# A change to a kernel

A Trainium2 kernel in raw Bass. Each change is traced through the code before it is run; then its result is given, and at the end why.

## The inputs

From the reference program:

~~~python
D_MODEL = 1024
BATCH = 1
SEQ = 512
DEPTH = 2
GRID_W = 64
CTX_LEN = 256
N_MIXERS = 3
DN_ALPHA = (2 * DEPTH) ** 0.25
DN_BETA = (8 * DEPTH) ** -0.25
LN_EPS = 1e-5
RK_HEAD = 64
RK_HEADS = D_MODEL // RK_HEAD
RK_DECAY_LORA = 64
RK_ICLR_LORA = 64
RK_GATE_LORA = 128
RK_DECAY_SCALE = math.exp(-0.5)
RK_GN_EPS = 64e-5
POOL_WINDOWS = (2, 4, 8, 16)
POOL_GROUP = D_MODEL // len(POOL_WINDOWS)
GDN_HEAD = 128
GDN_HEADS = D_MODEL // GDN_HEAD
GDN_CONV = 4
GDN_CHUNK = 64
GDN_NORM_EPS = 1e-6
GDN_IN = 4 * D_MODEL + 4 * GDN_HEADS
D_FF = 2816
N_EXPERTS = 8
TOP_K = 2
D_FF_EXPERT = 1408
N_RWKV_LAYERS = len(range(0, DEPTH, N_MIXERS))
N_POOL_LAYERS = len(range(1, DEPTH, N_MIXERS))
N_GDN_LAYERS = len(range(2, DEPTH, N_MIXERS))
N_DENSE_LAYERS = len(range(0, DEPTH, 2))
N_MOE_LAYERS = len(range(1, DEPTH, 2))
DEPTH_2 = 1
HEAD_DIM = 64
MIX_WIDTH = D_MODEL
WIDTH_A = MIX_WIDTH // 2
WIDTH_B = MIX_WIDTH - WIDTH_A
N_HEADS_A = WIDTH_A // HEAD_DIM
CONV_WIDTH = 3
def setup_inputs(seed=0):
    out = dict(first_inputs(seed))
    for name, value in second_inputs(seed + 1).items():
        if name != "x":
            out[name + "_2"] = value
    return out
def setup_inputs(seed=0):
    import zlib
    import numpy as np
    out = dict(_drawn_inputs(seed))
    spreads = {}
    factors = {'ctx': 5.675,
     'c_ctx': 5.844,
     'rk_w1': 3.408,
     'rk_w2': 3.507,
     'rk_k_k': 6.218,
     'rk_lnx_g': 3.09,
     'rk_lnx_b': 8.0,
     'moe_router_b': 5.662,
     'norm1_g_2': 3.198,
     'q_norm_a_2': 8.0,
     'k_norm_a_2': 8.0,
     'q_norm_b_2': 8.0,
     'k_norm_b_2': 8.0,
     'lambda_q1_2': 3.799,
     'lambda_k1_2': 3.555,
     'lambda_q2_2': 4.277,
     'lambda_k2_2': 3.64,
     'conv_b_2': 5.056}
    for name, (base, spread) in spreads.items():
        noise = np.random.default_rng([zlib.crc32(name.encode()), seed]).standard_normal(out[name].shape)
        drawn = base * np.exp(spread * noise) if base else spread * noise
        out[name] = jnp.asarray(drawn.astype(out[name].dtype))
    for name, factor in factors.items():
        out[name] = (out[name] * factor).astype(out[name].dtype)
    return out
~~~

## The kernel

This version passes the check below. Parts that the changes do not touch are left out, as marked.

~~~python
from contextlib import ExitStack
import numpy as np
from concourse import mybir
from concourse.bass import AP, IndirectOffsetOnAxis, ds
F32 = mybir.dt.float32
I32 = mybir.dt.int32
F32R = mybir.dt.float32r
ALU = mybir.AluOpType
ACT = mybir.ActivationFunctionType
AX = mybir.AxisListType.X
P = 128
D = 1024
KT = D // P
# ... lines 14 to 19 left out
FT = FF // P
NE = 8
FE = 1408
ET = FE // P
TT = SEQ // P
# ... lines 25 to 27 left out
ALPHA = float((2 * 2) ** 0.25)
# ... lines 29 to 59 left out
    def __init__(self, sem, names, first=0):
        self.sem, self.names, self.next, self.first = sem, list(names), 0, first
        assert len(set(self.names)) == len(self.names)
    def at(self, name, it=0):
        return it * len(self.names) + self.names.index(name) + (1 + self.first)
# ... lines 65 to 68 left out
    def did(self, name):
        assert self.names[self.next % len(self.names)] == name, (name, self.names[self.next % len(self.names)])
        self.next += 1
        return self.sem, 1
# ... lines 73 to 95 left out
class Split:
# ... lines 97 to 104 left out
    def rest(self, dve, s, trip):
        dve.wait_ge(self.ring.rounded[s], self.ring.splits[s] + trip + 1)
        w = self.ring.buf[s][:, 0:self.width]
        self.nc.vector.tensor_tensor(self.lo[s], w, self.hi[s].bitcast(F32), ALU.subtract).then_inc(self.ring.split[s], 1)
# ... lines 109 to 131 left out
class Stream:
    EARLY, HALF = 9, FT // 2
    def __init__(self, kernel, ctx, name, up=FT):
        self.nc, self.ring, self.name, self.UP = kernel.nc, kernel.ring, name, up
        self.hi, self.lo = ([ctx.enter_context(self.nc.sbuf_tensor(f"sb_{q}_{name}{i}", [P, 2 * KT * P], F32R)) for i in range(2)]
                            for q in ("hi", "lo"))
        self.w_hi, self.w_lo, self.half, self.x_hi, self.x_lo = (
            kernel.sem(f"{name}_{q}") for q in ("weights_leading", "weights_rest", "half_used", "hidden_leading", "hidden_rest"))
# ... lines 140 to 146 left out
        n, at, width = self.where(item)
        before = item - 2
# ... lines 149 to 156 left out
    def rest(self, dve, item):
        n, at, width = self.where(item)
        dve.wait_ge(self.w_hi, item + 1)
        self.nc.vector.tensor_tensor(self.lo[item % 2][:, 0:width], self.ring.buf[n % SLOTS][:, at:at + width],
                                     self.hi[item % 2][:, 0:width].bitcast(F32), ALU.subtract).then_inc(self.w_lo, 1)
    def up(self, pe, ps, n, hi, lo, entered=None):
# ... lines 163 to 198 left out
class Entry:
    def __init__(self, kernel, ctx, name, src, own, gamma, beta, layer, scale, shift, SQ, R, H, HH=None, HL=None):
        self.k, self.nc, self.src, self.own, self.SQ, self.R, self.H, self.HH, self.HL = kernel, kernel.nc, src, own, SQ, R, H, HH, HL
# ... lines 202 to 210 left out
        self.dve_m = kernel.marks(name + "_dve", (["s01", "s23", "s03"] + [f"c{k}" for k in range(KT)] if center else
                                                  ["q7", "q6", "s67", "q5", "s57"]) + ["by"] + ["scaled"] * center + ["plus", "rec"]
                                  + [x for k in range(KT + 2) for x in [f"n{k}"] * (k < KT) + [f"h{k - 2}"] * (k >= 2 and k % 2 == 0)]
                                   * (HH is not None))
# ... lines 215 to 218 left out
    def tensor(self, pe, idle=None):
        ps, src, SQ, mean = self.k.ps, self.src, self.SQ, self.k.con("mean")
        if self.center:
            for x, part in enumerate((src[:, 6, :], src[:, 7, :], SQ[:, 2, :], SQ[:, 0, :])):
                if x == 2:
                    pe.wait_ge(self.pool_m.sem, self.pool_m.at("s45"))
                if x == 3:
                    pe.wait_ge(self.dve_m.sem, self.dve_m.at("s03"))
                last = pe.matmul(ps[:, 6, :], mean, part, start=(x == 0), stop=(x == 3))
            last.then_inc(*self.pe_m.did("mean"))
        for k in self.squares:
            pe.wait_ge(self.act_m.sem, self.act_m.at(f"q{k}"))
            last = self.k.quarter_sums(pe, SQ[:, k, :], k == 0, k == KT - 1)
            self.k.keep_warm(pe, 0, 1, P)
        if not self.center:
            pe.wait_ge(self.dve_m.sem, self.dve_m.at("s57"))
            last = self.k.quarter_sums(pe, SQ[:, 7, :], False, True)
        last.then_inc(*self.pe_m.did("var"))
        self.k.keep_warm(pe, 0, 2)
        pe.wait_ge(self.dve_m.sem, self.dve_m.at("rec"))
        self.k.quarter_spread(pe, self.R).then_inc(*self.pe_m.did("wide"))
        self.k.keep_warm(pe, 0, idle or 5)
    def scalar_sums(self, act, weights):
        S, dve_m, act_m = self.nc.scalar, self.dve_m, self.act_m
# ... lines 243 to 251 left out
    def scalar(self, act, weights, ahead=None):
        S, dve_m, act_m = self.nc.scalar, self.dve_m, self.act_m
# ... lines 254 to 268 left out
        V, SQ, R, src, own, dve_m, act_m, ps = (self.nc.vector, self.SQ, self.R, self.src, self.own, self.dve_m, self.act_m, self.k.ps)
# ... lines 270 to 297 left out
    def vector(self, dve, weights):
        V, src, own, dve_m, act_m = self.nc.vector, self.src, self.own, self.dve_m, self.act_m
        self.vector_sums(dve, weights)
        def whole(k):
            if k % 2:
                dve.wait_ge(act_m.sem, act_m.at(f"h{k}"))
            else:
                dve.wait_ge(self.k.s_hi, self.k.parted + k + 1)
                V.tensor_scalar(self.H[:, k, :], own[:, k, :], self.cols[:, 0, k:k + 1], self.cols[:, 1, k:k + 1], ALU.mult,
                                ALU.add).then_inc(*dve_m.did(f"h{k}"))
                dve.wait_ge(dve_m.sem, dve_m.at(f"h{k}"))
            V.tensor_tensor(self.HL[:, k, :], self.H[:, k, :], self.HH[:, k, :].bitcast(F32), ALU.subtract).then_inc(self.k.s_lo, 1)
        for k in range(KT + 2):
            if k < KT:
                V.tensor_tensor(self.k.quarters(own[:, k, :]), self.k.quarters(src[:, k, :]), self.k.factor(), ALU.mult).then_inc(*dve_m.did(f"n{k}"))
            if k >= 2:
                whole(k - 2)
class Norm:
    def __init__(self, kernel, src, gamma, beta, layer, scale, shift, SQ, R):
        self.k, self.nc, self.src, self.gamma, self.beta, self.SQ, self.R = kernel, kernel.nc, src, gamma, beta, SQ, R
        self.layer, self.scale, self.shift = layer, scale, shift
        tiles = range(KT)
        self.pe_m, self.act_m, self.dve_m, self.pool_m = (Marks(sem, names, at) for sem, names, at in zip(kernel.norm_sems, (
            ["mean", "var", "wide"], [f"q{k}" for k in tiles] + ["root"] + [f"x{k}" for k in tiles],
            ["s01", "s23", "s03"] + [f"c{k}" for k in tiles] + ["rec"] + [f"n{k}" for k in tiles] + [f"h{k}" for k in tiles],
            ["s45"]), kernel.normed))
# ... lines 324 to 327 left out
    def tensor(self, pe, idle):
        ps, src, SQ, mean = self.k.ps, self.src, self.SQ, self.k.con("mean")
        for x, part in enumerate((src[:, 6, :], src[:, 7, :], SQ[:, 2, :], SQ[:, 0, :])):
            if x == 2:
                pe.wait_ge(self.pool_m.sem, self.pool_m.at("s45"))
            if x == 3:
                pe.wait_ge(self.dve_m.sem, self.dve_m.at("s03"))
            last = pe.matmul(ps[:, 6, :], mean, part, start=(x == 0), stop=(x == 3))
        last.then_inc(*self.pe_m.did("mean"))
        for k in range(KT):
            pe.wait_ge(self.act_m.sem, self.act_m.at(f"q{k}"))
            last = self.k.quarter_sums(pe, SQ[:, k, :], k == 0, k == KT - 1)
            self.k.keep_warm(pe, 0, 1, P)
        last.then_inc(*self.pe_m.did("var"))
        self.k.keep_warm(pe, 0, 2)
        pe.wait_ge(self.dve_m.sem, self.dve_m.at("rec"))
        self.k.quarter_spread(pe, self.R).then_inc(*self.pe_m.did("wide"))
        self.k.keep_warm(pe, 0, idle)
    def scalar(self, act, weights):
        S, src, dve_m, act_m = self.nc.scalar, self.src, self.dve_m, self.act_m
# ... lines 348 to 356 stand in the diff
                         scale=self.gamma[:, k:k + 1]).then_inc(*act_m.did(f"x{k}"))
    def vector(self, dve, weights):
        V, src, SQ, R, ps, dve_m, act_m = self.nc.vector, self.src, self.SQ, self.R, self.k.ps, self.dve_m, self.act_m
        for a, b in ((0, 1), (2, 3)):
            V.tensor_tensor(SQ[:, a // 2, :], src[:, a, :], src[:, b, :], ALU.add).then_inc(*dve_m.did(f"s{a}{b}"))
        dve.wait_ge(dve_m.sem, dve_m.at("s23"))
        V.tensor_tensor(SQ[:, 0, :], SQ[:, 0, :], SQ[:, 1, :], ALU.add).then_inc(*dve_m.did("s03"))
        dve.wait_ge(self.pe_m.sem, self.pe_m.at("mean"))
        for k in range(KT):
            V.tensor_tensor(src[:, k, :], src[:, k, :], ps[:, 6, :], ALU.subtract).then_inc(*dve_m.did(f"c{k}"))
        weights()
        dve.wait_ge(act_m.sem, act_m.at("root"))
        V.reciprocal(R[:, 0:P], R[:, 0:P]).then_inc(*dve_m.did("rec"))
        dve.wait_ge(self.pe_m.sem, self.pe_m.at("wide"))
        for k in range(KT):
            V.tensor_tensor(self.k.quarters(src[:, k, :]), self.k.quarters(src[:, k, :]), self.k.factor(), ALU.mult).then_inc(*dve_m.did(f"n{k}"))
        mod = self.k.mod
        for k in range(KT):
            dve.wait_ge(act_m.sem, act_m.at(f"x{k}"))
            V.tensor_scalar(self.k.H[:, k, :], self.k.X[:, k, :], mod[:, self.layer, self.scale + k, 0:1],
                            mod[:, self.layer, self.shift + k, 0:1], ALU.mult, ALU.add).then_inc(*dve_m.did(f"h{k}"))
# ... lines 378 to 394 left out
def project(pe, ring, ps, n, m_tiles, k_tiles, moving, width=BANK, between=None):
# ... lines 396 to 405 left out
class Kernel:
# ... lines 407 to 410 left out
    def sb(self, ctx, name, *shape):
        return ctx.enter_context(self.nc.sbuf_tensor("sb_" + name, [P, *shape], F32))
    def right(self, ctx, name):
        return ctx.enter_context(self.nc.sbuf_tensor("sb_" + name, [P, KT, SEQ], F32, side="right"))
    def before(self, name, *shape):
        with self.nc.sbuf_tensor(f"sb_{name}", [P, *shape], F32) as early:
            pass
        return early
    def shared(self, ctx, name, *shape):
        with self.nc.sbuf_tensor(f"sb_{name}", [P, *shape], F32) as whole:
            pass
        return whole, ctx.enter_context(self.nc.sbuf_tensor(f"sb_{name}_rest", [P, *shape], F32R))
    def marks(self, name, names, first=0):
        return Marks(self.sem(name), names, first)
    def sem(self, name):
        sem = self.nc.alloc_semaphore(name=name)
        self.held.append(sem)
        return sem
# ... lines 429 to 435 left out
    def con(self, name, i=0, n=P):
        a = CONST[name][0] + i
        return self.cst[:, a:a + n] if a < KEPT else self.masks[:, a - KEPT:a - KEPT + n]
    def keep_warm(self, pe, bank, products, width=BANK):
        for _ in range(products):
            pe.matmul(self.ps[:, bank, 0:width], self.con("ones"), self.cst[:, 0:width], start=True, stop=True)
# ... lines 442 to 462 left out
            self.mod = self.sb(ctx, "mod", 3, 48, 2)
            self.tiny = self.sb(ctx, "tiny", 8)
            self.cs = self.sb(ctx, "c_silu", 3, KT, 2)
            self.ps = ctx.enter_context(nc.psum_tensor("ps", [P, 8, BANK], F32))
# ... lines 467 to 486 left out
    def rwkv(self):
        YG = xr = self.B0
        with ExitStack() as mix:
# ... lines 490 to 493 left out
            with ExitStack() as parts:
                XKL, XVL, XVH, SPARE = (parts.enter_context(self.nc.sbuf_tensor(f"sb_{n}", [P, KT, TOK], F32R))
# ... lines 496 to 502 left out
    def opening(self, h, xx, xk, xv, xr, TW, TA, TG, s_wr, KV1, s_kst, XKL, XVL, XVH, SPARE):
        nc, A, ring, ps, mod = self.nc, self.A, self.ring, self.ps, self.mod
        S, V, G = nc.scalar, nc.vector, nc.gpsimd
# ... lines 506 to 509 left out
        s_in = [self.sem(f"open_w_in{i}") for i in range(NADA)]
        s_x, s_lw, s_hd, s_ha = self.sem("x_in"), self.sem("lora_in"), self.sem("h_dve"), self.sem("h_act")
        s_shd, s_shp = self.sem("shift_dve"), self.sem("shift_pool")
        dve_m = self.marks("mix_dve", [f"{q}{k}" for q in ("xa",) for k in range(KT)] + ["xg"]
                           + [f"{q}{k}" for q in ("xk", "xv") for k in range(KT)] + ["xr"])
# ... lines 515 to 527 left out
        with ExitStack() as st:
# ... lines 529 to 531 left out
            XH, XL, whole = (XKH, XVH), (XKL, XVL), (xk, xv)
# ... lines 533 to 545 left out
            with nc.Block() as block:
# ... lines 547 to 659 left out
                def _(act):
# ... lines 661 to 678 left out
                    def weights(c):
                        act.wait_ge(s_in[c], 32)
                        if c >= 3:
                            act.wait_ge(s_kd, c - 2)
                            act.wait_ge(s_vd, c - 2)
                        S.activation(w_hi[c % 3], raw[c % 3], ACT.Copy).then_inc(s_wh, 1)
# ... lines 685 to 723 left out
                def _(pool):
# ... lines 725 to 735 left out
                    for k in range(4, KT):
                        to, back = (CTX + GRID_W, CTX) if k < 6 else (CTX, CTX + GRID_W)
# ... lines 738 to 779 left out
                    def weights(c):
                        dve.wait_ge(s_wh, c + 1)
                        V.tensor_tensor(w_lo[c % 3], raw[c % 3], w_hi[c % 3].bitcast(F32), ALU.subtract).then_inc(s_wl, 1)
# ... lines 783 to 843 left out
    def pairs(self, TW, TA, TG, YG, xr, s_wr, s_kst):
        nc, A, ring, ps = self.nc, self.A, self.ring, self.ps
        V, S, G = nc.vector, nc.scalar, nc.gpsimd
# ... lines 847 to 963 left out
        with ExitStack() as st:
# ... lines 965 to 996 left out
            with nc.Block() as block:
# ... lines 998 to 1131 left out
                def _(pe):
# ... lines 1133 to 1196 left out
                    for kind, p, x in plan:
# ... lines 1198 to 1229 left out
                        def at(d):
                            return slice(chunk_at(n, d), chunk_at(n, d) + CH)
# ... lines 1232 to 1316 left out
                        elif head == "Y":
# ... lines 1318 to 1320 left out
                            for d in range(2):
                                to = d * CH
# ... lines 1323 to 1331 left out
                def _(act):
# ... lines 1333 to 1405 left out
                    for kind, p, x in plan:
# ... lines 1407 to 1445 left out
                        elif head == "Y":
# ... lines 1447 to 1449 left out
                            to, step = chunk_at(n, 0) - CTX, SEQ + chunk_at(n, 1) - chunk_at(n, 0)
# ... lines 1451 to 1540 left out
    def residual(self, name, src, n, m_tiles, k_tiles, moving, layer, gate, alpha, load_x=None, parts=False):
        with ExitStack() as st:
            split = None
            if parts:
                split = Split(self.nc, st, self.ring, name, m_tiles * k_tiles * P)
                split.whole = [moving(k) for k in range(k_tiles)]
                split.x_hi, split.x_lo = (st.enter_context(self.nc.sbuf_tensor(f"sb_{name}_{q}", [P, k_tiles, SEQ], F32R))
                                          for q in ("xh", "xl"))
            self.residual_block(name, src, n, m_tiles, k_tiles, moving, layer, gate, alpha, load_x, split)
        if parts:
            self.parted += k_tiles
            split.end(n)
        else:
            self.ring.end(n)
    def residual_block(self, name, src, n, m_tiles, k_tiles, moving, layer, gate, alpha, load_x, split):
        nc, ring, ps, X = self.nc, self.ring, self.ps, self.X
        T = X if alpha is None else self.T
        V = nc.vector
# ... lines 1559 to 1620 left out
    def norm(self, name, src, gamma, beta, layer, scale, shift):
        with ExitStack() as st:
            SQ, R = self.sb(st, name + "sq", KT, SEQ), self.sb(st, name + "r", SEQ)
            whole = Norm(self, src, gamma, beta, layer, scale, shift, SQ, R)
# ... lines 1625 to 1639 left out
    def ffn(self):
        nc, A, ring, ps, H, X, mod = self.nc, self.A, self.ring, self.ps, self.H, self.X, self.mod
        S, V = nc.scalar, nc.vector
# ... lines 1643 to 1646 left out
        NB, UP = 24, 16
# ... lines 1648 to 1651 left out
        with ExitStack() as st:
            HID, REST = self.shared(st, "hid", FT, SEQ)
            G, ACC = self.sb(st, "silu", SLOTS, SEQ), self.sb(st, "ada_acc", 2, BANK)
            AW = [H[:, 4 * i:4 * i + 4, :].rearrange("p k n -> p (k n)") for i in range(2)]
            def ada_load(sp, j):
                for half in range(2):
                    if j:
                        sp.wait_ge(s_ada, KT * (j - 1) + 4 * half + 4)
                    sp.dma_start(AW[half], A["w_ada"][NB + 2 * j + half]).then_inc(s_aw[half], 16)
# ... lines 1661 to 1700 left out
            def whole(k):
                return HID[:, k, :]
            with nc.Block() as block:
                @block.sync
                def _(sp):
                    for s, trip, c in steps(FT + KT):
# ... lines 1707 to 1710 left out
                            sp.dma_start(ring.buf[s][:, 0:FT * P], A["w_ffn2"][c - FT]).then_inc(ring.loaded[s], 16)
                        if c == 6:
# ... lines 1713 to 1720 stand in the diff
                    with pool.Fori(0, ITEMS + 2) as i:
                        pool.dma_start(self.A["x_rows"][ds(i * P, P), :], self.A["zeros"][:, 0:D]).then_inc(s_zero, 16)
# ... lines 1723 to 1726 left out
                def _(pe):
                    enter.tensor(pe)
                    for c in range(FT):
                        flow.up(pe, ps, c, lambda k: HH[:, k, :], lambda k: HL[:, k, :], (self.s_lo, self.parted))
                        if 5 <= c < 5 + UP:
# ... lines 1732 to 1738 left out
                def _(act):
                    enter.scalar(act, lambda: flow.leading(act, 0), lambda: flow.leading(act, 1))
                    for s, trip, c in steps(FT):
# ... lines 1742 to 1745 left out
                        if c == 12:
                            act.wait_ge(enter.act_m.sem, enter.act_m.at(f"x{KT - 1}"))
                            S.activation(X[:, :, :], X[:, :, :], ACT.Copy, scale=ALPHA).then_inc(s_scaled, 1)
# ... lines 1749 to 1758 left out
                def _(dve):
                    enter.vector(dve, lambda: flow.rest(dve, 0))
                    for s, trip, c in steps(FT):
# ... lines 1762 to 1769 left out
                        V.tensor_tensor(whole(c), G[:, s, :], ps[:, 2 * s + 1, :], ALU.mult).then_inc(ring.drained[s], 1)
# ... lines 1771 to 1796 left out
        self.T = self.right(self.t, "t_again")
    def pool(self):
        nc, ring, ps, X, T = self.nc, self.ring, self.ps, self.X, self.T
        V, S = nc.vector, nc.scalar
        R, WIDE = SEQ // GRID_W, GRID_W + 2 * PADW
# ... lines 1802 to 1805 left out
        s_w, s_pe, s_a, s_zero = (self.sem(f"pool_{q}") for q in ("w", "done", "scaled", "edges"))
        s_made, s_tok, s_rows = (self.sem(f"pool_{q}") for q in ("matrix", "by_token", "rows_copied"))
        dve_m = self.marks("pool_dve", [f"n{k}" for k in order] + [x for g in narrow for x in
                                                                  [f"s{g}.{i}" for i in range(g + 1)] + [f"mean{g}", f"pooled{g}"]] + ["gps"])
        act_m = self.marks("pool_act", [f"h{k}" for k in order] + [f"x{k}" for k in order])
        Q, MADE = self.B0, 11
        with ExitStack() as st:
# ... lines 1813 to 1822 left out
            with nc.Block() as block:
# ... lines 1824 to 1827 left out
                def _(pool):
# ... lines 1829 to 1831 left out
                    G = nc.gpsimd
                    for at in (0, PADW + GRID_W):
                        G.memset(eye[0][:, :, at:at + PADW], 0.0).then_inc(s_made, 1)
                    G.tensor_scalar(eye[0][:, :, inside], grid(self.con("id")), 1.0, None, ALU.mult).then_inc(s_made, 1)
# ... lines 1836 to 1847 left out
                            G.tensor_tensor(MAT[:, i - 2, :], MAT[:, i - 2, :], self.con("id"), ALU.subtract).then_inc(s_made, 1)
# ... lines 1849 to 1898 left out
                def _(dve):
                    def mine(name):
                        dve.wait_ge(dve_m.sem, dve_m.at(name))
# ... lines 1902 to 1929 left out
                    V.tensor_tensor(gps[:, :], self.col("pscale", 0, 8), self.mod[:, 1, 16:24, 0], ALU.mult).then_inc(
                        *dve_m.did("gps"))
                    mine("gps")
                    for x, m in enumerate(order):
                        dve.wait_ge(s_a, x + 1)
                        dve.wait_ge(s_pe, x + 1)
                        V.scalar_tensor_tensor(out=T[:, m, :], in0=ps[:, m, :], scalar=gps[:, m:m + 1], in1=T[:, m, :],
                                               op0=ALU.mult, op1=ALU.add)
    def moe(self):
        with ExitStack() as st:
            self.row_at = st.enter_context(self.nc.sbuf_tensor("sb_row_at", [P, TT, 2], I32))
            self.items = st.enter_context(self.nc.sbuf_tensor("sb_items", [P, ITEMS + 2], I32))
            self.gates = self.sb(st, "gates", TT, 2)
            self.experts()
            self.collect()
        self.norm("ln11", self.T, self.col("lng", 24, 8), self.col("lnb", 24, 8), 1, 8, 0)
    def token_rows(self, buf, t):
        return buf[:, 2 * t:2 * t + 2, :].rearrange("p a n -> p (a n)")
    def experts(self):
        nc, A, ring, ps, H = self.nc, self.A, self.ring, self.ps, self.H
        HT, EXTRA = self.T, ITEMS - NE
        s_rc, s_l, s_pre, s_tr, s_ht, s_spread = (self.sem(q) for q in (
            "router_in", "logits", "prefix", "h_turned", "h_rows", "rows_spread"))
        route = self.marks("router_dve", ["number", "flat", "lg", "gt", "eq", "eqlow", "beats", "rank", "first", "sel", "second", "max", "shift",
                                          "pre", "cnt", "pick", "gtc", "nt", "excl", "start", "fixed", "end", "total", "ge",
# ... lines 1955 to 1961 stand in the diff
        assert ROUND % SLOTS == 0 and KT * 2 * HCOL == SLOT and ET * YCOL == SLOT
        HTB = (3, 4, 3)
# ... lines 1964 to 1970 left out
        def trip_marks(name, names):
            return self.marks(name, names, len(names))
# ... lines 1973 to 1976 left out
        dve_m = trip_marks("moe_dve", [f"hid{c}" for c in range(5)] + ["t0", "hid5", "hid6", "t1", "hid7", "t2", "x0", "x1"])
# ... lines 1978 to 1980 left out
        with ExitStack() as st:
# ... lines 1982 to 1984 left out
            G, HR = self.sb(st, "esilu", 2, HCOL), self.sb(st, "hid_rows", FE)
            YO = self.sb(st, "y_rows_out", D)
            (XH, XL), (HH, HL) = parted("x_feat", KT, P), parted("hid_feat", 12, P)
            with nc.sbuf_tensor("sb_moe_w_first", [P, SLOT], F32):
                SQ = self.before("moe_squares", KT + 1, SEQ)
            WH, WL = parted("moe_w", SLOTS, SLOT)
            whole = Norm(self, self.T, self.col("lng", 16, 8), self.col("lnb", 16, 8), 1, 32, 24, SQ[:, 0:KT, :], SQ[:, KT, :])
            raw = [*ring.buf, *(t[:, :, :].rearrange("p k n -> p (k n)")[:, 0:SLOT] for t in (self.B0, self.H, self.T))]
            L = self.sb(st, "logit", TT, NE)
# ... lines 1994 to 2000 left out
            rw, rb, low = self.sb(st, "rw", KT * NE), self.sb(st, "rb", NE), G[:, 1, 0:NE * NE]
# ... lines 2002 to 2004 left out
            flat = HR[:, 2 * P:2 * P + SEQ]
# ... lines 2006 to 2012 left out
            with nc.Block() as block:
# ... lines 2014 to 2016 left out
                def _(sp):
# ... lines 2018 to 2026 left out
                    sp.dma_start(rw[:, :], A["w_router"]).then_inc(s_rc, 16)
# ... lines 2028 to 2045 left out
                    sp.wait_ge(route.sem, route.at("items"))
# ... lines 2047 to 2055 left out
                def _(pe):
                    def turn_x(half):
                        for k in range(4):
                            at = (4 * half + k) * P
                            last = pe.transpose(ps[:, XB[half], k * P:(k + 1) * P], XI[:, at:at + P], self.con("id"))
                        return last
                    def turn_hidden(b, i):
                        pe.wait_ge(dve_m.sem, dve_m.at(f"hid{min(UP - 1, ((4 * b + 4) * P - 1) // HCOL)}", i))
                        for k in range(4 * b, min(4 * b + 4, ET)):
                            last = pe.transpose(ps[:, HTB[b], (k % 4) * P:(k % 4 + 1) * P], HR[:, k * P:(k + 1) * P],
                                                self.con("id"))
                        last.then_inc(*pe_m.did(f"t{b}"))
                    def three(out, x_hi, x_lo, w_hi, w_lo, first, end):
# ... lines 2069 to 2081 stand in the diff
                            n = 2 * t + g
                            if n >= 4:
                                pe.wait_ge(s_ht, n - 3)
                            for k in range(4):
# ... lines 2086 to 2097 stand in the diff
                            last = pe.matmul(ps[:, 7, t * NE:(t + 1) * NE], before[:, :] if u == t else self.con("ones"),
                                             sel[:, u, :], start=(u == 0), stop=(u == t))
                    for u in range(TT):
                        last = pe.matmul(ps[:, 7, TT * NE:(TT + 1) * NE], self.con("ones"), sel[:, u, :],
                                         start=(u == 0), stop=(u == TT - 1))
                    last.then_inc(s_pre, 1)
                    self.keep_warm(pe, 4, 2)
                    pe.wait_ge(s_ht, 8)
                    pe.wait_ge(route.sem, route.at("pick"))
                    for half in range(2):
                        for k in range(4):
                            for t in range(TT):
                                last = pe.matmul(ps[:, XB[half], k * P:(k + 1) * P], HT[:, 2 * t + half, k * P:(k + 1) * P],
# ... lines 2111 to 2113 left out
                    pe.wait_ge(route.sem, route.at("items"))
                    n = count(pe)
                    pe.wait_ge(s_first_t, 2)
                    with pe.Fori(0, n) as i:
                        for c in range(ROUND):
                            s, at = slot_at(c, i)
                            pe.wait_ge(parts[s], at + RAW // SLOTS + 1)
                            if c < UP:
                                if c == 0:
                                    pe.wait_ge(dve_m.sem, dve_m.at("x1", i - 1))
                                if c < 2:
                                    pe.wait_ge(dve_m.sem, dve_m.at(f"hid{UP - 2 + c}", i - 1))
# ... lines 2126 to 2134 left out
                            else:
# ... lines 2136 to 2140 left out
                                for k in range(ET):
                                    if j == 0 and k == 8:
                                        turn_hidden(2, i)
                                        pe.wait_ge(s_x, i * 16 + 16)
                                        for half in range(2):
                                            turn_x(half).then_inc(*pe_m.did(f"x{half}"))
# ... lines 2147 to 2153 left out
                def _(act):
# ... lines 2155 to 2172 left out
                    for half in range(2):
                        act.wait_ge(s_picked, half + 1)
                        S.activation(XH[:, 4 * half:4 * half + 4, :], ps[:, XB[half], :].rearrange("p (k n) -> p k n", n=P),
                                     ACT.Copy).then_inc(s_first_hi, 1)
                    act.wait_ge(route.sem, route.at("items"))
                    n = count(act)
                    with act.Fori(0, n) as i:
                        def turned(b):
# ... lines 2181 to 2192 left out
                        for half in range(2):
                            act.wait_ge(pe_m.sem, pe_m.at(f"x{half}", i))
                            S.activation(XH[:, 4 * half:4 * half + 4, :], ps[:, XB[half], :].rearrange("p (k n) -> p k n", n=P),
                                         ACT.Copy).then_inc(*act_m.did(f"x{half}"))
# ... lines 2197 to 2204 left out
                def _(dve):
# ... lines 2206 to 2208 left out
                    def rest(c, i, between=None):
                        s, at = slot_at(c, i)
                        dve.wait_ge(rounded[s], at + 1)
                        if between is not None:
                            rest_of(c, i, slice(0, SLOT // 2))
                            between()
                        rest_of(c, i, slice(SLOT // 2 if between is not None else 0, SLOT)).then_inc(parts[s], 1)
                    def x_rest(half):
                        b = ps[:, XB[half], :].rearrange("p (k n) -> p k n", n=P)
                        return V.tensor_tensor(XL[:, 4 * half:4 * half + 4, :], b, XH[:, 4 * half:4 * half + 4, :].bitcast(F32),
                                               ALU.subtract)
                    def mine(name):
# ... lines 2221 to 2233 stand in the diff
                    own = L[:, :, :].unsqueeze(3).broadcast_to(full)
                    V.tensor_tensor(cmp[:, :, :, :], other, own, ALU.is_gt).then_inc(*did("gt"))
                    V.tensor_tensor(eq[:, :, :, :], other, own, ALU.is_equal).then_inc(*did("eq"))
                    mine("eq")
                    tie = low[:, :].rearrange("p (a b) -> p a b", b=NE).unsqueeze(1).broadcast_to(full)
                    V.tensor_tensor(eq[:, :, :, :], eq[:, :, :, :], tie, ALU.mult).then_inc(*did("eqlow"))
                    mine("eqlow")
                    V.tensor_tensor(cmp[:, :, :, :], cmp[:, :, :, :], eq[:, :, :, :], ALU.add).then_inc(*did("beats"))
                    mine("beats")
                    V.tensor_reduce(rank[:, :, :], cmp[:, :, :, :], AX, ALU.add).then_inc(*did("rank"))
                    mine("rank")
                    V.tensor_scalar(first[:, :, :], rank[:, :, :], 0.5, None, ALU.is_lt).then_inc(*did("first"))
                    V.tensor_scalar(sel[:, :, :], rank[:, :, :], 1.5, None, ALU.is_lt).then_inc(*did("sel"))
                    mine("sel")
                    V.tensor_tensor(second[:, :, :], sel[:, :, :], first[:, :, :], ALU.subtract).then_inc(*did("second"))
                    V.tensor_reduce(mx[:, :, 0:1], L[:, :, :], AX, ALU.max).then_inc(*did("max"))
# ... lines 2250 to 2255 stand in the diff
                    mine("pre")
                    for t in range(TT):
                        last = V.tensor_scalar(pick[:, t, :], number, row[:, t, 0:1], sel[:, t, 0:1], ALU.is_equal, ALU.mult)
                    last.then_inc(*did("pick"))
                    mine("cnt")
                    V.tensor_tensor(c3[:, :, :], cnt[:, :].unsqueeze(2).broadcast_to([P, NE, 3]),
                                    steps[:, 1:4].unsqueeze(1).broadcast_to([P, NE, 3]), ALU.is_gt).then_inc(*did("gtc"))
                    mine("gtc")
                    V.tensor_reduce(nt[:, :], c3[:, :, :], AX, ALU.add).then_inc(*did("nt"))
                    mine("nt")
# ... lines 2266 to 2304 left out
                    V.tensor_copy(self.row_at[:, :, :], rowf[:, :, :]).then_inc(*did("rows"))
# ... lines 2306 to 2322 left out
                    V.tensor_reduce(self.gates[:, :, 1:2], tmp2[:, :, :], AX, ALU.add).then_inc(*did("gates"))
                    n = count(dve)
                    with dve.Fori(0, n) as i:
                        def turned(b):
# ... lines 2327 to 2340 left out
                        for half in range(2):
                            dve.wait_ge(act_m.sem, act_m.at(f"x{half}", i))
                            x_rest(half).then_inc(*dve_m.did(f"x{half}"))
# ... lines 2344 to 2346 left out
                def _(pool):
# ... lines 2348 to 2352 left out
                    pool.wait_ge(route.sem, route.at("rows"))
                    pool.wait_ge(s_ht, 8)
                    for t in range(TT):
                        for c in range(2):
                            nc.gpsimd.indirect_dma_start(
                                A["x_rows"], IndirectOffsetOnAxis(ap=self.row_at[:, t, c:c + 1], axis=0),
                                self.token_rows(HT, t), None).then_inc(s_spread, 16)
# ... lines 2360 to 2369 left out
                        pool.sem_inc(*pool_m.did("y_written"))
    def collect(self):
        nc, A, ps, T, X = self.nc, self.A, self.ps, self.T, self.X
# ... lines 2373 to 2380 stand in the diff
                for t in range(TT):
# ... lines 2382 to 2419 stand in the diff
        with ExitStack() as st:
            NORM = self.before("qkv_squares", KT + 1, SEQ)
            QK = self.sb(st, "qk", 16, SEQ)
# ... lines 2423 to 2428 left out
        self.residual("wout", A["w_out"], 4, 2, KT, lambda k: self.B0[:, k, :], 2, 16, None, parts=True)
# ... lines 2430 to 2432 left out
    def qkv(self, QK, VV, lam, NORM, s_g):
        nc, A, ring, ps, H = self.nc, self.A, self.ring, self.ps, self.H
        V, S = nc.vector, nc.scalar
# ... lines 2436 to 2438 left out
        lam_d, lam_p, lam_a = self.marks("lam_dve", ["prod", "sub", "lam"]), self.sem("lam_pe"), self.sem("lam_act")
# ... lines 2440 to 2443 left out
        with nc.sbuf_tensor("sb_qkv_hh", [P, KT, SEQ], F32R, side="right") as HH:
            with nc.sbuf_tensor("sb_qkv_hl", [P, KT, SEQ], F32R, side="right") as HL:
                pass
        self.T, self.B0 = self.right(self.t, "t_more"), self.right(self.b, "b0_more")
        with ExitStack() as st:
            SQ, R = H, self.sb(st, "qk_r", SEQ)
# ... lines 2450 to 2454 left out
            with nc.Block() as block:
# ... lines 2456 to 2476 left out
                def _(pe):
# ... lines 2478 to 2481 left out
                    def values(c, tiles):
                        half = c % 2
# ... lines 2484 to 2604 left out
    def heads(self, QK, VV, lam, O, s_g):
        nc, ps = self.nc, self.ps
        V, S, G = nc.vector, nc.scalar, nc.gpsimd
# ... lines 2608 to 2634 left out
                                   (dve_names, "scale", tile_at(n, WIDE_A)), (dve_names, "oa", tile_at(n, OUT_A)),
# ... lines 2636 to 2640 left out
        pe_m, act_m, dve_m = self.marks("at_pe", pe_names), self.marks("at_act", act_names), self.marks("at_dve", dve_names)
        pool_m = self.marks("at_pool", [f"q{t}.{kind}" for t in range(TT) for kind in (1, 0)])
        s_gain = self.sem("gain_scaled")
        with ExitStack() as st:
# ... lines 2645 to 2647 left out
            flat = self.H[:, :, :].rearrange("p k n -> p (k n)")
# ... lines 2649 to 2849 left out
        nc, A, ring, ps, X, H, mod = self.nc, self.A, self.ring, self.ps, self.X, self.H, self.mod
        V, S = nc.vector, nc.scalar
# ... lines 2852 to 3100 left out
~~~

## The check

Each version is built for the chip and then run in the instruction-level simulator with its race detector on. The run must end, and the outputs must be finite and agree with the reference within bounds. A version can fail by a data race, a semaphore race, a deadlock, NaN or inf, wrong values, a read of memory that it has not written, or a refusal by the build. The simulator fills memory that was never written with NaN and refuses most reads of bytes that still belong to an earlier tile.

## Change 1, to the kernel above

~~~diff
--- before.py
+++ after.py
@@ -348,9 +348,9 @@
         for k in range(KT):
             act.wait_ge(dve_m.sem, dve_m.at(f"c{k}"))
             S.activation(self.SQ[:, k, :], src[:, k, :], ACT.Square).then_inc(*act_m.did(f"q{k}"))
-        weights()
         act.wait_ge(self.pe_m.sem, self.pe_m.at("var"))
         S.activation(self.R[:, 0:P], self.k.ps[:, 7, 0:P], ACT.Sqrt, bias=self.k.tiny[:, 0:1]).then_inc(*act_m.did("root"))
+        weights()
         for k in range(KT):
             act.wait_ge(dve_m.sem, dve_m.at(f"n{k}"))
             S.activation(self.k.X[:, k, :], src[:, k, :], ACT.Identity, bias=self.beta[:, k:k + 1],
@@ -1713,8 +1713,9 @@
                             sp.wait_ge(self.s_lo, self.parted + KT)
                         if 6 <= c < 6 + UP:
                             ada_load(sp, c - 6)
-                        if c >= FT:
-                            ada_load(sp, UP + c - FT)
+                        if c > FT:
+                            ada_load(sp, UP + c - FT - 1)
+                    ada_load(sp, NB - 1)
                 @block.gpsimd
                 def _(pool):
                     enter.pool()
@@ -1955,7 +1956,7 @@
                                           "past", "of", "held", "capped", "items", "later", "later128", "base", "over", "row", "jump",
                                           "moved", "ra0", "ra1", "rb0", "rb1", "rows",
                                           "num", "den", "rec", "gate", "ga0", "ga1", "gb0", "gates"])
-        s_exp, s_number, s_lt = self.sem("router_exp"), self.sem("row_numbers"), self.sem("logits_turned")
+        s_exp, s_number = self.sem("router_exp"), self.sem("row_numbers")
         V, S = nc.vector, nc.scalar
         UP, DOWN = FE // HCOL, D // YCOL
         ROUND = UP + DOWN
@@ -2069,13 +2070,15 @@
                         pe.matmul(out, x_lo, w_hi, start=first, stop=False)
                         pe.matmul(out, x_hi, w_lo, start=False, stop=False)
                         return pe.matmul(out, x_hi, w_hi, start=False, stop=end)
-                    whole.tensor(pe, 2)
+                    whole.tensor(pe, 8)
                     pe.wait_ge(s_rc, 80)
                     pe.matmul(ps[:, 6, 0:P], self.con("ones"), before[:, :], start=True, stop=True).then_inc(s_number, 1)
-                    self.keep_warm(pe, 0, 3)
                     for k in range(KT):
                         pe.wait_ge(whole.dve_m.sem, whole.dve_m.at(f"h{k}"))
-                        last = pe.matmul(ps[0:NE, 4, :], rw[:, k * NE:(k + 1) * NE], H[:, k, :], start=(k == 0), stop=(k == KT - 1))
+                        for g in range(4):
+                            last = pe.matmul(ps[32 * g:32 * g + NE, 4, 0:P].rearrange("p (a n) -> p a n", n=32), rw[:, k * NE:(k + 1) * NE],
+                                             H[:, k, :].rearrange("p (a g n) -> p a g n", g=4, n=32)[:, :, g, :],
+                                             start=(k == 0), stop=(k == KT - 1))
                     last.then_inc(s_l, 1)
                     for t in range(TT):
                         for g in range(2):
@@ -2086,12 +2089,6 @@
                                 last = pe.transpose(ps[:, n % 4, k * P:(k + 1) * P], H[:, 4 * g + k, t * P:(t + 1) * P],
                                                     self.con("id"))
                             last.then_inc(s_tr, 1)
-                            if n == 1:
-                                pe.wait_ge(route.sem, route.at("flat"))
-                                for u in range(TT):
-                                    last = pe.matmul(ps[:, 6, u * NE:(u + 1) * NE], flat[0:NE, u * P:(u + 1) * P],
-                                                     self.con("id")[0:NE, 0:NE], start=True, stop=True)
-                                last.then_inc(s_lt, 1)
                     pe.wait_ge(route.sem, route.at("sel"))
                     for t in range(TT):
                         for u in range(t + 1):
@@ -2221,13 +2218,13 @@
                         dve.wait_ge(route.sem, route.at(name))
                     did = route.did
                     full = [P, TT, NE, NE]
-                    whole.vector(dve, lambda: rest(0, 0))
+                    whole.vector(dve, lambda: None)
                     dve.wait_ge(s_number, 1)
                     V.tensor_copy(number, ps[:, 6, 0:P]).then_inc(*did("number"))
                     dve.wait_ge(s_l, 1)
-                    V.tensor_copy(flat[0:NE, :], ps[0:NE, 4, :]).then_inc(*did("flat"))
-                    dve.wait_ge(s_lt, 1)
-                    V.tensor_tensor(L[:, :, :], ps[:, 6, 0:TT * NE].rearrange("p (t e) -> p t e", e=NE),
+                    V.transpose(flat[:, 0:P], ps[:, 4, 0:P]).then_inc(*did("flat"))
+                    mine("flat")
+                    V.tensor_tensor(L[:, :, :], flat[:, 0:P].rearrange("p (t n) -> p t n", n=32)[:, :, 0:NE],
                                     rb[:, :].unsqueeze(1).broadcast_to([P, TT, NE]), ALU.add).then_inc(*did("lg"))
                     mine("lg")
                     other = L[:, :, :].unsqueeze(2).broadcast_to(full)
@@ -2250,6 +2247,7 @@
                     mine("max")
                     V.tensor_tensor(Z[:, :, :], L[:, :, :], mx[:, :, 0:1].broadcast_to([P, TT, NE]),
                                     ALU.subtract).then_inc(*did("shift"))
+                    rest(0, 0)
                     dve.wait_ge(s_pre, 1)
                     V.tensor_copy(row[:, :, :], ps[:, 7, 0:TT * NE].rearrange("p (t e) -> p t e", e=NE)).then_inc(*did("pre"))
                     V.tensor_copy(cnt[:, :], ps[:, 7, TT * NE:(TT + 1) * NE]).then_inc(*did("cnt"))
@@ -2373,8 +2371,8 @@
         V, S = nc.vector, nc.scalar
         YA, YB = self.B0, self.H
         s_in = [self.sem(f"moe_back{t}") for t in range(TT)]
-        s_t, s_pe, s_left = self.sem("moe_T"), self.sem("moe_turned"), self.sem("first_bank_read")
-        dve_m = self.marks("collect_dve", [f"{q}{t}" for t in range(TT) for q in ("a", "b")])
+        s_act, s_pe, s_dve = self.sem("moe_T_then_gated"), self.sem("moe_turned"), self.sem("summed_then_first_bank_read")
+        s_first = [self.sem(f"first_choice_back{t}") for t in range(TT)]
         with nc.Block() as block:
             @block.gpsimd
             def _(pool):
@@ -2382,38 +2380,47 @@
                     for c, buf in enumerate((YA, YB)):
                         nc.gpsimd.indirect_dma_start(
                             self.token_rows(buf, t), None, A["y_rows"],
-                            IndirectOffsetOnAxis(ap=self.row_at[:, t, c:c + 1], axis=0)).then_inc(s_in[t], 16)
+                            IndirectOffsetOnAxis(ap=self.row_at[:, t, c:c + 1], axis=0)).then_inc((s_first, s_in)[c][t], 16)
             @block.scalar
             def _(act):
-                S.activation(T[:, :, :], X[:, :, :], ACT.Copy, scale=ALPHA).then_inc(s_t, 1)
+                S.activation(T[:, :, :], X[:, :, :], ACT.Copy, scale=ALPHA).then_inc(s_act, 1)
+                for t in range(TT):
+                    ya = self.token_rows(YA, t)
+                    act.wait_ge(s_first[t], 16)
+                    S.activation(ya, ya, ACT.Copy, scale=self.gates[:, t, 0:1]).then_inc(s_act, 1)
             @block.tensor
             def _(pe):
                 self.keep_warm(pe, 7, 8)
                 for t in range(TT):
-                    pe.wait_ge(dve_m.sem, dve_m.at(f"b{t}"))
+                    pe.wait_ge(s_dve, t + 1)
                     for m in range(KT):
                         last = pe.transpose(ps[:, m, t * P:(t + 1) * P], YA[:, 2 * t + m // 4, (m % 4) * P:(m % 4 + 1) * P],
                                             self.con("id"))
-                        if t == TT - 1:
+                        if t % 2:
                             last.then_inc(s_pe, 1)
-                pe.wait_ge(s_left, 1)
+                pe.wait_ge(s_dve, TT + 1)
                 self.keep_warm(pe, 0, 4)
             @block.vector
             def _(dve):
+                def residual(half, tiles):
+                    to = slice(half * TT // 2 * P, (half + 1) * TT // 2 * P)
+                    for m in tiles:
+                        dve.wait_ge(s_pe, half * KT + m + 1)
+                        last = V.scalar_tensor_tensor(out=T[:, m, to], in0=ps[:, m, to], scalar=self.mod[:, 1, 40 + m, 0:1],
+                                                      in1=T[:, m, to], op0=ALU.mult, op1=ALU.add)
+                        if half and m == 0:
+                            last.then_inc(s_dve, 1)
                 for t in range(TT):
                     ya, yb = self.token_rows(YA, t), self.token_rows(YB, t)
-                    dve.wait_ge(s_in[t], 32)
-                    V.tensor_scalar(ya, ya, self.gates[:, t, 0:1], None, ALU.mult).then_inc(*dve_m.did(f"a{t}"))
-                    dve.wait_ge(dve_m.sem, dve_m.at(f"a{t}"))
+                    dve.wait_ge(s_in[t], 16)
+                    dve.wait_ge(s_act, t + 2)
                     V.scalar_tensor_tensor(out=ya, in0=yb, scalar=self.gates[:, t, 1:2], in1=ya,
-                                           op0=ALU.mult, op1=ALU.add).then_inc(*dve_m.did(f"b{t}"))
-                dve.wait_ge(s_t, 1)
-                for m in range(KT):
-                    dve.wait_ge(s_pe, m + 1)
-                    last = V.scalar_tensor_tensor(out=T[:, m, :], in0=ps[:, m, :], scalar=self.mod[:, 1, 40 + m, 0:1],
-                                                  in1=T[:, m, :], op0=ALU.mult, op1=ALU.add)
-                    if m == 0:
-                        last.then_inc(s_left, 1)
+                                           op0=ALU.mult, op1=ALU.add).then_inc(s_dve, 1)
+                    if t == TT // 2:
+                        dve.wait_ge(s_act, 1)
+                        residual(0, range(KT // 2))
+                residual(0, range(KT // 2, KT))
+                residual(1, range(KT))
     def attention(self):
         nc, A, ring, ps, X, T, H, mod = self.nc, self.A, self.ring, self.ps, self.X, self.T, self.H, self.mod
         V, S = nc.vector, nc.scalar
~~~

### Trace

**Step 1. Hunks.**
1. `Norm.scalar`: `weights()` moves after the `root` activation. Touches R[:, 0:P], ps bank 7, and whatever the callback rounds.
2. ffn sync queue: the late `ada_load` calls shift one step, the last going after the loop. Touches AW (in H), `s_aw`, `s_ada`.
3. experts: `s_lt` is removed.
4. experts PE: idle 8 instead of 2, and a `keep_warm` of 3 removed (bank 0). Router logits go to bank 4, cols 0:128, at partitions 32g..32g+7; the second product into bank 6 is gone.
5. experts DVE: the norm callback becomes empty. A 32x32 transpose goes bank 4 -> `flat[:, 0:P]`, L is read from that, and `rest(0, 0)` moves after `shift`.
6. collect: `s_act`, `s_pe`, `s_dve`, `s_first[t]`, `s_in[t]`. Act gates YA, and DVE's residual is split into two token halves over the eight banks.

**Step 2. Moved `weights()`.** Can DVE, ACT and PE now wait in a ring? ACT issues q0..q7, waits `var`, issues root, then rounds. PE's `var` needs only the q marks (and `mean`, from DVE and pool sums). If DVE waits in its own callback for ACT's rounding, the `var` ahead of that rounding needs nothing that DVE issues later. PE's wait for `rec` comes after `var` is signalled. No cycle. Does rounding overwrite R? SQ was placed behind a `[P, SLOT]` hole. SLOT is 8*2*HCOL. With UP = 8, HCOL = 176 and SLOT = 2816 floats (11264 bytes); item 0's slot is in the hole, before SQ. The body of ACT's callback is left out, but `rest(0, 0)` pairs with item 0.

**Step 3. `ada_load`.** FT = 22, KT = 8, so c runs 0..29. c = 6..21 gives j = 0..15; c = 23..29 gives j = 16..22; after the loop, j = 23. All 24 appear once, in order. First shifted one: c = 23, j = 16, waits for `s_ada` 8*15+4 and +8, product 15, which PE reaches near c = 20. Middle: c = 26, j = 19. Does PE need j = 16+m before the ring slot that the queue must first refill (item 22+m+1) is freed? That refill reuses a slot several items back, already consumed by PE. The consumer's lines 1732 to 1738 are left out; nothing printed makes a cycle.

**Step 4. Router product.** The moving view is H[:, k, :] as (a g n) with g=4, n=32, so a=4; slice g is [128, 4, 32]. Output `ps[32*g:32*g + NE, 4, 0:P]` is [8, 4, 32]. Token a*128+32g+n lands at partition 32g+e, column 32a+n. Output starts 0, 32, 64, 96 are the legal column tile positions. Do four open groups in one bank clear each other? The Trainium skill (PSUM) says the start flag clears the bank only on the quadrants written, and groups in different quadrants are independent. Each g has its own quadrant, so the accumulation over k stands. The signal sits on the last matmul, and matmuls complete in program order.

**Step 5. DVE transpose.** Block (g, a) turns into flat[32g+n, 32a+e], which is L[p=32g+n, t=a, e]. The view `(t n) n=32` with 0:NE picks exactly that. Partitions 8..31 of each quadrant are read unwritten by this product. Is it NaN memory? ps is one tensor for the kernel, and pool's final loop already reads `ps[:, m, :]` for all eight m, so bank 4 holds written bytes; the junk falls in columns 8..31 of each block, never read. `mine("flat")` orders the read; "flat" is still second in the mark list. The other tenants of HR (lines 2006 to 2012) are left out.

**Step 6. Bank 4 and bank 6 reuse.** `keep_warm(pe, 4, 2)` follows PE's wait for `sel`, later than the transpose. Bank 6 is read as `number` before `flat`, and the product that followed is gone. With `s_lt` go both its wait and its increment. Fine.

**Step 7. Late `rest(0, 0)`.** It waits for rounded[0], given by ACT after root, and increments parts[0], which PE reads only in the round loop. ACT's exp depends on `shift`, already issued. PE's prefix depends on `sel`. No ring.

**Step 8. Collect semaphores.** Gathers: c=0 adds 16 to s_first[t], c=1 adds 16 to s_in[t], one DMA each, so 16 means landed. ACT: s_act = 1 for T, then t+2 after gating block t. DVE waits for s_act t+2 and s_in[t] 16, sums, and s_dve = t+1. PE waits for s_dve t+1. s_pe grows at t=1 (1..8) and t=3 (9..16). residual(0, m) waits for m+1, residual(1, m) for 8+m+1. The last s_dve increment gives 5 = TT+1. Each semaphore has one incrementing engine in order. T is ordered by s_act >= 1. No hang: PE's t=1 needs s_dve 2, already given when DVE reaches the residual at t=2.

**Step 9. Banks in collect.** Follow t=2. DVE's sum increments s_dve to 3, then DVE runs `residual(0, range(KT // 2))`, reading `ps[:, m, 0:256]` for m = 0..3 once s_pe >= m+1. PE, on s_dve >= 3, runs `pe.transpose(ps[:, m, t * P:(t + 1) * P], ...)` with t=2, writing columns 256:384 of bank m, m = 0..7. Is anything between PE's write of bank 0 at t=2 and DVE's read of bank 0? DVE's wait is met by t=1's transpose; PE's wait is met by the sum issued before the read. Neither waits for the other. Bytes are disjoint, but both take the same 2 KiB bank on all four quadrants. The Trainium skill (PSUM) says a TensorE write and a VectorE access to one bank × quadrant collide even at disjoint columns, with wrong data, and that guarding must be by bank × quadrant.

**Step 10. Second meeting.** At t=3, s_dve = 4 frees PE to write columns 384:512 of banks 0..7, while DVE runs residual(0, 4..7) on banks 4..7, needing only s_pe 5..8, already met. Unordered again. residual(1, m) waits for t=3's bank m, the last PE write there, and is clean; bank 0's `keep_warm` waits for TT+1, also clean. The older form had DVE read bank m only after the last write into it.

**Step 11. Weighing.** Steps 2 to 8 close on printed lines, apart from omitted callback bodies, the ffn consumer and the other tenants of HR. The finding is the unordered PE write and DVE read of banks 0..3 at t=2, then 4..7 at t=3; both sides are released by the same increment, so overlap is likely and no ordering exists on any schedule. The remaining doubt is whether the detector counts same-bank, disjoint-byte accesses. If it does not, the values would come out right. The forecast is a data race of the PSUM bank kind in `collect`.

Verdict before the run: it fails with a data race (chance of passing: 30 in 100).

### Result

The version failed with a data race.

~~~text
PsumBankConflict: PSUM bank conflict (core 0): PE WRITE(ps) and the earlier DVE READ(ps) both use PSUM bank 0, partitions 0-31, and nothing orders them: the earlier instruction is DVE instruction #2422 and engine PE is only synchronized with DVE instructions through #2421.
Prior Instruction I-22943 : DVE TensorScalarPtr wait:S[moe_turned]>=1 out=[dt.float32@sb_t_again_set:[[4096, 128], [1, 256]]] in=[dt.float32@ps_set:[[4096, 128], [1, 256]], dt.float32@sb_mod_set+176:[[288, 128], [1, 1]], dt.float32@sb_t_again_set:[[4096, 128], [1, 256]]] op0=AluOpType.mult reverse0=False op1=AluOpType.add reverse1=False apply_transpose=False is_tensor_scalar_addr=False is_scalar_tensor_tensor=True is_tensor_tensor_scan=False negate_second_output=False 
Current Instruction I-22908 :  PE Matmult wait:S[summed_then_first_bank_read]>=3 out=[dt.float32@ps_set+256:[[4096, 128], [1, 128]]] in=[dt.float32@sb_consts_set:[[896, 128], [1, 128]], dt.float32@sb_b0_again_set+2048:[[4096, 128], [1, 128]]] start_tensor_calc=True stop_tensor_calc=True is_transpose=True tile_size=(128, 128) tile_position=(0, 0) 
~~~

## Trying a fix

Step 9 found it. The PE Matmult, waiting for `summed_then_first_bank_read` >= 3, writes `ps` from offset 256; DVE #2422, waiting for `moe_turned` >= 1, reads 256 columns from offset 0 of bank 0. Synchronization reaches only #2421, the sum. Step 10's meeting needs the same cure.

~~~diff
--- before.py
+++ after.py
@@ -2395,6 +2395,7 @@
                     pe.wait_ge(s_dve, t + 1)
                     for m in range(KT):
-                        last = pe.transpose(ps[:, m, t * P:(t + 1) * P], YA[:, 2 * t + m // 4, (m % 4) * P:(m % 4 + 1) * P],
-                                            self.con("id"))
+                        at = (2 * (m % 2) + t % 2) * P
+                        last = pe.transpose(ps[:, t // 2 * (KT // 2) + m // 2, at:at + P],
+                                            YA[:, 2 * t + m // 4, (m % 4) * P:(m % 4 + 1) * P], self.con("id"))
                         if t % 2:
                             last.then_inc(s_pe, 1)
@@ -2406,6 +2407,8 @@
                     to = slice(half * TT // 2 * P, (half + 1) * TT // 2 * P)
                     for m in tiles:
-                        dve.wait_ge(s_pe, half * KT + m + 1)
-                        last = V.scalar_tensor_tensor(out=T[:, m, to], in0=ps[:, m, to], scalar=self.mod[:, 1, 40 + m, 0:1],
+                        dve.wait_ge(s_pe, half * KT + m // 2 * 2 + 2)
+                        at = m % 2 * 2 * P
+                        last = V.scalar_tensor_tensor(out=T[:, m, to], in0=ps[:, half * (KT // 2) + m // 2, at:at + 2 * P],
+                                                      scalar=self.mod[:, 1, 40 + m, 0:1],
                                                       in1=T[:, m, to], op0=ALU.mult, op1=ALU.add)
                         if half and m == 0:
~~~

Token half 0 now fills banks 0..3 and half 1 banks 4..7, two feature tiles per bank. DVE's early reads therefore meet no bank that PE writes at t=2 or t=3. Waiting for the odd tile of each pair, counts 2 to 8 and 10 to 16, also orders reads after the last write into a bank. The closing `keep_warm` follows every read of bank 0. The main risk is a later fault that the stopped run hid. Chance of passing: 87 in 100.

The patched version passed the check.

The run confirms that the ordering now satisfies the race detector and that the values stay within bounds; the patched version was not run on a chip. The patch cures the fault by giving each token half its own four banks, and keeps the early half-0 read. It gives up one overlap: an even tile's read now also waits for the transpose of the odd tile that shares its bank. No hunk was tested alone.

## Why change 1 failed

The rule that decides the case is the Trainium skill's on PSUM: accesses by two engines must be ordered per bank × 32-partition quadrant, even where the columns are disjoint. Before the change DVE read each bank only after the last token tile had been transposed into it, so no transpose into a bank remained when its read began, and `s_left` held PE's closing `keep_warm` until bank 0 had been read.

A chip could be harmed whenever the two accesses meet in time: the skill says that such a pair raises PSUM_COLLISION and that colliding reads mostly return wrong data. On a chip this is not run.

The trace in hindsight. Step 9 decided it, naming the exact pair. Step 11's "both sides are released by the same increment" is false. The increment of `s_dve` to 3 releases PE alone; DVE's read waits for `s_pe` 1, given at t=1, as step 9 itself had said. Steps 10 and 11 list banks 4..7 only for t=3, but t=2's writes there are unordered with half 0's reads too, since `s_pe` does not move at t=2. The first run settles the doubt over disjoint columns: the detector objects by bank. Steps 2, 3 and 5 leaned on left-out callback bodies, the ffn consumer and the other tenants of HR; the patched version leaves those parts unchanged and passes.

To carry over. When a reader of PSUM is changed to start on part of a bank before a producer on another engine has finished it, check that waits, direct or through other engines, order the read against each of the producer's remaining writes into the same bank and quadrant, not merely into the same columns.
